# Deferred head normalisation and its order against the early output-projection fillers

A Trainium2 kernel in Tile, reviewed for correctness before it was run.

## The reference

~~~python
import math
import jax, jax.numpy as jnp
from jax import lax
import numpy as np
D_MODEL = 1024
BATCH = 1
SEQ = 1024
DEPTH = 1
HEAD_DIM = 64
DIFF_HEADS = 4
DIFF_WIDTH = DIFF_HEADS * 2 * HEAD_DIM
NSA_HEADS = 8
NSA_KV_HEADS = 2
NSA_GROUP = NSA_HEADS // NSA_KV_HEADS
NSA_WIDTH = NSA_HEADS * HEAD_DIM
NSA_KV_WIDTH = NSA_KV_HEADS * HEAD_DIM
CMP_BLOCK = 32
CMP_STRIDE = 16
CMP_HIDDEN = 128
SEL_BLOCK = 64
SEL_TOPN = 16
WINDOW = 512
N_GATES = 3 * NSA_HEADS
Q_BLOCK = 128
SEL_Q_BLOCK = 32
MIX_WIDTH = DIFF_WIDTH + NSA_WIDTH
D_FF = -(-8 * D_MODEL // (3 * 256)) * 256
N_ALIBI = DIFF_HEADS + NSA_HEADS
LN_EPS = 1e-5
RMS_EPS = 1e-5
NEG_INF = -1e30
DEEPNORM_ALPHA = (2.0 * DEPTH) ** 0.25
DEEPNORM_BETA = (8.0 * DEPTH) ** -0.25
OFF_DQ = 0
OFF_DK = OFF_DQ + DIFF_WIDTH
OFF_DV = OFF_DK + DIFF_WIDTH
OFF_NQ = OFF_DV + DIFF_WIDTH
OFF_CK = OFF_NQ + NSA_WIDTH
OFF_CV = OFF_CK + NSA_KV_WIDTH
OFF_SK = OFF_CV + NSA_KV_WIDTH
OFF_SV = OFF_SK + NSA_KV_WIDTH
OFF_WK = OFF_SV + NSA_KV_WIDTH
OFF_WV = OFF_WK + NSA_KV_WIDTH
OFF_G = OFF_WV + NSA_KV_WIDTH
N_IN = OFF_G + N_GATES
kernel_name = "hybrid_diffattn_nsa_alibi_deepnorm"
def lambda_init(layer_idx):
    return 0.8 - 0.6 * math.exp(-0.3 * layer_idx)
def alibi_slopes():
    return jnp.asarray(2.0 ** (-8.0 * (np.arange(N_ALIBI) + 1) / N_ALIBI), dtype=jnp.float32)
def layer_norm(x, g, b):
    xf = x.astype(jnp.float32)
    mu = xf.mean(-1, keepdims=True)
    var = jnp.square(xf - mu).mean(-1, keepdims=True)
    return ((xf - mu) * lax.rsqrt(var + LN_EPS) * g.astype(jnp.float32) + b.astype(jnp.float32)).astype(x.dtype)
def rms_norm(x, g):
    xf = x.astype(jnp.float32)
    return (xf * lax.rsqrt(jnp.mean(xf * xf, -1, keepdims=True) + RMS_EPS) * g.astype(jnp.float32)).astype(x.dtype)
def masked_softmax(s, mask):
    s = jnp.where(mask, s.astype(jnp.float32), NEG_INF)
    return jax.nn.softmax(s, axis=-1) * mask
def diff_attention(q, k, v, lq1, lk1, lq2, lk2, subln_g, slopes, lam_init):
    B, T = q.shape[0], q.shape[1]
    dt = v.dtype
    f32 = jnp.float32
    lam = (jnp.exp(jnp.sum(lq1.astype(f32) * lk1.astype(f32)))
           - jnp.exp(jnp.sum(lq2.astype(f32) * lk2.astype(f32))) + lam_init)
    scale = HEAD_DIM ** -0.5
    nq = T // Q_BLOCK
    qb = q.reshape(B, nq, Q_BLOCK, DIFF_HEADS, 2, HEAD_DIM).swapaxes(0, 1)
    kpos = jnp.arange(T)
    def block(args):
        qi, q_blk = args
        qpos = qi * Q_BLOCK + jnp.arange(Q_BLOCK)
        dist = (qpos[:, None] - kpos[None, :]).astype(f32)
        s = jnp.einsum('bqhcd,bkhcd->bhcqk', q_blk, k).astype(f32) * scale
        s = s - slopes[None, :, None, None, None] * dist
        p = masked_softmax(s, dist >= 0)
        a = p[:, :, 0] - lam * p[:, :, 1]
        return jnp.einsum('bhqk,bkhe->bqhe', a.astype(dt), v)
    o = lax.map(block, (jnp.arange(nq), qb))
    o = o.swapaxes(0, 1).reshape(B, T, DIFF_HEADS, 2 * HEAD_DIM)
    o = (rms_norm(o, subln_g).astype(jnp.float32) * (1.0 - lam_init)).astype(dt)
    return o.reshape(B, T, DIFF_WIDTH)
def compress_kv(kv, pe, w1, w2):
    B, T = kv.shape[0], kv.shape[1]
    n_cmp = (T - CMP_BLOCK) // CMP_STRIDE + 1
    idx = jnp.arange(n_cmp)[:, None] * CMP_STRIDE + jnp.arange(CMP_BLOCK)[None, :]
    blk = kv[:, idx] + pe[None, None, :, None, :]
    blk = jnp.moveaxis(blk, 3, 2).reshape(B, n_cmp, NSA_KV_HEADS, CMP_BLOCK * HEAD_DIM)
    return jax.nn.gelu(blk @ w1) @ w2
def nsa_attention(q, ck, cv, sk, sv, wk, wv, gates, pe_k, w1_k, w2_k, pe_v, w1_v, w2_v, slopes):
    B, T = q.shape[0], q.shape[1]
    dt = q.dtype
    f32 = jnp.float32
    G, Hg = NSA_KV_HEADS, NSA_GROUP
    scale = HEAD_DIM ** -0.5
    t = jnp.arange(T)
    kc = compress_kv(ck, pe_k, w1_k, w2_k)
    vc = compress_kv(cv, pe_v, w1_v, w2_v)
    n_cmp = kc.shape[1]
    cmp_start = jnp.arange(n_cmp) * CMP_STRIDE
    mask_c = (cmp_start + CMP_BLOCK - 1)[None, :] <= t[:, None]
    s_c = jnp.einsum('btghd,bngd->btghn', q, kc) * scale
    p_cmp = masked_softmax(s_c, mask_c[None, :, None, None, :])
    o_cmp = jnp.einsum('btghn,bngd->btghd', p_cmp.astype(dt), vc)
    n_sel = T // SEL_BLOCK
    sel_start = jnp.arange(n_sel) * SEL_BLOCK
    overlap = ((cmp_start[:, None] <= sel_start[None, :] + SEL_BLOCK - 1)
               & (cmp_start[:, None] + CMP_BLOCK - 1 >= sel_start[None, :])).astype(f32)
    imp = jnp.einsum('btghn,ns->btgs', p_cmp, overlap)
    cur = t // SEL_BLOCK
    blk = jnp.arange(n_sel)
    forced = (blk[None, :] == 0) | (blk[None, :] == cur[:, None]) | (blk[None, :] == cur[:, None] - 1)
    future = blk[None, :] > cur[:, None]
    imp = jnp.where(forced[None, :, None, :], jnp.inf,
                    jnp.where(future[None, :, None, :], -jnp.inf, imp))
    top_n = min(SEL_TOPN, n_sel)
    _, sel_idx = lax.top_k(imp, top_n)
    ks_blk = sk.reshape(B, n_sel, SEL_BLOCK, G, HEAD_DIM).transpose(0, 3, 1, 2, 4)
    vs_blk = sv.reshape(B, n_sel, SEL_BLOCK, G, HEAD_DIM).transpose(0, 3, 1, 2, 4)
    nqc = T // SEL_Q_BLOCK
    qc = q.reshape(B, nqc, SEL_Q_BLOCK, G, Hg, HEAD_DIM).swapaxes(0, 1)
    ic = sel_idx.reshape(B, nqc, SEL_Q_BLOCK, G, top_n).swapaxes(0, 1)
    b_ix = jnp.arange(B)[:, None, None, None]
    g_ix = jnp.arange(G)[None, None, :, None]
    n_keys = top_n * SEL_BLOCK
    def sel_block(args):
        ci, q_blk, i_blk = args
        kg = ks_blk[b_ix, g_ix, i_blk].reshape(B, SEL_Q_BLOCK, G, n_keys, HEAD_DIM)
        vg = vs_blk[b_ix, g_ix, i_blk].reshape(B, SEL_Q_BLOCK, G, n_keys, HEAD_DIM)
        qpos = ci * SEL_Q_BLOCK + jnp.arange(SEL_Q_BLOCK)
        kpos = (i_blk[..., None] * SEL_BLOCK + jnp.arange(SEL_BLOCK)).reshape(B, SEL_Q_BLOCK, G, n_keys)
        dist = (qpos[None, :, None, None] - kpos).astype(f32)
        s = jnp.einsum('bqghd,bqgkd->bqghk', q_blk, kg).astype(f32) * scale
        s = s - slopes[None, None, :, :, None] * dist[:, :, :, None, :]
        p = masked_softmax(s, (dist >= 0)[:, :, :, None, :])
        return jnp.einsum('bqghk,bqgkd->bqghd', p.astype(dt), vg)
    o_sel = lax.map(sel_block, (jnp.arange(nqc), qc, ic))
    o_sel = o_sel.swapaxes(0, 1).reshape(B, T, G, Hg, HEAD_DIM)
    kwp = jnp.pad(wk, ((0, 0), (WINDOW, 0), (0, 0), (0, 0)))
    vwp = jnp.pad(wv, ((0, 0), (WINDOW, 0), (0, 0), (0, 0)))
    nq = T // Q_BLOCK
    qb = q.reshape(B, nq, Q_BLOCK, G, Hg, HEAD_DIM).swapaxes(0, 1)
    span = WINDOW + Q_BLOCK
    def win_block(args):
        qi, q_blk = args
        start = qi * Q_BLOCK
        kblk = lax.dynamic_slice_in_dim(kwp, start, span, axis=1)
        vblk = lax.dynamic_slice_in_dim(vwp, start, span, axis=1)
        qpos = start + jnp.arange(Q_BLOCK)
        kpos = start - WINDOW + jnp.arange(span)
        dist_i = qpos[:, None] - kpos[None, :]
        mask = (dist_i >= 0) & (dist_i < WINDOW) & (kpos >= 0)[None, :]
        dist = dist_i.astype(f32)
        s = jnp.einsum('bqghd,bkgd->bqghk', q_blk, kblk).astype(f32) * scale
        s = s - slopes[None, None, :, :, None] * dist[None, :, None, None, :]
        p = masked_softmax(s, mask[None, :, None, None, :])
        return jnp.einsum('bqghk,bkgd->bqghd', p.astype(dt), vblk)
    o_win = lax.map(win_block, (jnp.arange(nq), qb))
    o_win = o_win.swapaxes(0, 1).reshape(B, T, G, Hg, HEAD_DIM)
    o = gates[..., 0:1] * o_cmp + gates[..., 1:2] * o_sel + gates[..., 2:3] * o_win
    return o.reshape(B, T, NSA_WIDTH)
def setup_inputs(seed: int = 0) -> dict:
    key = jax.random.key(seed)
    ks = jax.random.split(key, 24)
    f32 = jnp.float32
    nrm = lambda k, shape, s: jax.random.normal(k, shape, f32) * s
    L = DEPTH
    col_scale = np.ones((N_IN,), np.float32)
    col_scale[OFF_DV:OFF_DV + DIFF_WIDTH] = DEEPNORM_BETA
    for off in (OFF_CV, OFF_SV, OFF_WV):
        col_scale[off:off + NSA_KV_WIDTH] = DEEPNORM_BETA
    w_in = nrm(ks[1], (L, D_MODEL, N_IN), D_MODEL ** -0.5) * jnp.asarray(col_scale)
    return {
        "x": nrm(ks[0], (BATCH, SEQ, D_MODEL), 1.0),
        "w_in": w_in,
        "diff_lq1": nrm(ks[2], (L, HEAD_DIM), 0.1),
        "diff_lk1": nrm(ks[3], (L, HEAD_DIM), 0.1),
        "diff_lq2": nrm(ks[4], (L, HEAD_DIM), 0.1),
        "diff_lk2": nrm(ks[5], (L, HEAD_DIM), 0.1),
        "diff_subln_g": 1.0 + nrm(ks[6], (L, 2 * HEAD_DIM), 0.02),
        "cmp_pe_k": nrm(ks[7], (L, CMP_BLOCK, HEAD_DIM), 0.02),
        "cmp_w1_k": nrm(ks[8], (L, CMP_BLOCK * HEAD_DIM, CMP_HIDDEN), (CMP_BLOCK * HEAD_DIM) ** -0.5),
        "cmp_w2_k": nrm(ks[9], (L, CMP_HIDDEN, HEAD_DIM), CMP_HIDDEN ** -0.5),
        "cmp_pe_v": nrm(ks[10], (L, CMP_BLOCK, HEAD_DIM), 0.02),
        "cmp_w1_v": nrm(ks[11], (L, CMP_BLOCK * HEAD_DIM, CMP_HIDDEN), (CMP_BLOCK * HEAD_DIM) ** -0.5),
        "cmp_w2_v": nrm(ks[12], (L, CMP_HIDDEN, HEAD_DIM), CMP_HIDDEN ** -0.5),
        "w_out": nrm(ks[13], (L, MIX_WIDTH, D_MODEL), MIX_WIDTH ** -0.5 * DEEPNORM_BETA),
        "ln1_g": 1.0 + nrm(ks[14], (L, D_MODEL), 0.02),
        "ln1_b": nrm(ks[15], (L, D_MODEL), 0.02),
        "w_gate": nrm(ks[16], (L, D_MODEL, D_FF), D_MODEL ** -0.5),
        "w_up": nrm(ks[17], (L, D_MODEL, D_FF), D_MODEL ** -0.5),
        "w_down": nrm(ks[18], (L, D_FF, D_MODEL), D_FF ** -0.5 * DEEPNORM_BETA),
        "ln2_g": 1.0 + nrm(ks[19], (L, D_MODEL), 0.02),
        "ln2_b": nrm(ks[20], (L, D_MODEL), 0.02),
    }
def reference(x, w_in, diff_lq1, diff_lk1, diff_lq2, diff_lk2, diff_subln_g,
              cmp_pe_k, cmp_w1_k, cmp_w2_k, cmp_pe_v, cmp_w1_v, cmp_w2_v,
              w_out, ln1_g, ln1_b, w_gate, w_up, w_down, ln2_g, ln2_b):
    B, T, _ = x.shape
    slopes = alibi_slopes()
    diff_slopes = slopes[:DIFF_HEADS]
    nsa_slopes = slopes[DIFF_HEADS:].reshape(NSA_KV_HEADS, NSA_GROUP)
    for l in range(DEPTH):
        h = x @ w_in[l]
        dq = h[..., OFF_DQ:OFF_DK].reshape(B, T, DIFF_HEADS, 2, HEAD_DIM)
        dk = h[..., OFF_DK:OFF_DV].reshape(B, T, DIFF_HEADS, 2, HEAD_DIM)
        dv = h[..., OFF_DV:OFF_NQ].reshape(B, T, DIFF_HEADS, 2 * HEAD_DIM)
        nq = h[..., OFF_NQ:OFF_CK].reshape(B, T, NSA_KV_HEADS, NSA_GROUP, HEAD_DIM)
        kv = lambda o: h[..., o:o + NSA_KV_WIDTH].reshape(B, T, NSA_KV_HEADS, HEAD_DIM)
        gates = jax.nn.sigmoid(h[..., OFF_G:N_IN].reshape(B, T, NSA_KV_HEADS, NSA_GROUP, 3))
        o_diff = diff_attention(dq, dk, dv, diff_lq1[l], diff_lk1[l], diff_lq2[l], diff_lk2[l],
                                diff_subln_g[l], diff_slopes, lambda_init(l))
        o_nsa = nsa_attention(nq, kv(OFF_CK), kv(OFF_CV), kv(OFF_SK), kv(OFF_SV), kv(OFF_WK), kv(OFF_WV),
                              gates, cmp_pe_k[l], cmp_w1_k[l], cmp_w2_k[l],
                              cmp_pe_v[l], cmp_w1_v[l], cmp_w2_v[l], nsa_slopes)
        mix = jnp.concatenate([o_diff, o_nsa], axis=-1) @ w_out[l]
        x = layer_norm(DEEPNORM_ALPHA * x + mix, ln1_g[l], ln1_b[l])
        ffn = (jax.nn.silu(x @ w_gate[l]) * (x @ w_up[l])) @ w_down[l]
        x = layer_norm(DEEPNORM_ALPHA * x + ffn, ln2_g[l], ln2_b[l])
    return x
_drawn_inputs = setup_inputs
def setup_inputs(seed=0):
    import zlib
    import numpy as np
    out = dict(_drawn_inputs(seed))
    spreads = {}
    factors = {'diff_lk2': 5.802,
     'diff_subln_g': 8.0,
     'cmp_pe_k': 8.0,
     'cmp_w1_k': 6.856,
     'cmp_w2_k': 6.579,
     'cmp_pe_v': 8.0,
     'cmp_w1_v': 2.935,
     'ln1_g': 2.759,
     'ln1_b': 2.766,
     'ln2_g': 2.836,
     'ln2_b': 2.95}
    for name, (base, spread) in spreads.items():
        noise = np.random.default_rng([zlib.crc32(name.encode()), seed]).standard_normal(out[name].shape)
        drawn = base * np.exp(spread * noise) if base else spread * noise
        out[name] = __import__('jax').numpy.asarray(drawn.astype(out[name].dtype))
    for name, factor in factors.items():
        out[name] = (out[name] * factor).astype(out[name].dtype)
    return out
~~~

## The kernel before

This version produced NaN or inf:

~~~text
NonfiniteError: mix_d_69 has 16384 nan elements, 25%
~~~

Parts that the change does not touch are left out, as marked.

~~~python
import math
from contextlib import ExitStack
import numpy as np
import concourse.bass as bass
import concourse.tile as tile
from concourse import mybir
from concourse.masks import make_identity
from concourse._compat import with_exitstack
F32 = mybir.dt.float32
F32R = mybir.dt.float32r
AF = mybir.ActivationFunctionType
ALU = mybir.AluOpType
AX = mybir.AxisListType
P = 128
T = 1024
DM = 1024
NB = T // P
KT = DM // P
DFF = 2816
NF = DFF // P
NCMP = 63
WIN_BLOCKS = 5
AHEAD = 1.25
LOOK = 1
BACK_LATER = 60
FILL_LATER = 2000
BIG = 1.0e30
ALPHA = float(np.float32(2.0 ** 0.25))
LAM_INIT = 0.8 - 0.6 * math.exp(-0.3 * 0)
SLOPES = [float(v) for v in (2.0 ** (-8.0 * (np.arange(12) + 1) / 12)).astype(np.float32)]
EPS = 1e-5
@with_exitstack
def layer_kernel(ctx: ExitStack, tc: tile.TileContext, xT, x, w_t, w_vg, w_dv, lam_in, subln,
                 pe, w1, w2, w_out, ln1, w_gate, w_up, w_down, ln2, out):
    nc = tc.nc
    const = ctx.enter_context(tc.tile_pool(name="const", bufs=1))
    big = ctx.enter_context(tc.tile_pool(name="big", bufs=8))
    slots = ctx.enter_context(tc.tile_pool(name="slots", bufs=1))
    psum = ctx.enter_context(tc.tile_pool(name="psum", bufs=1, space=bass.MemoryType.PSUM))
    dram = ctx.enter_context(tc.tile_pool(name="dram", bufs=1, space=bass.MemoryType.DRAM))
    def ps_s():
        return psum.tile([P, 512], F32, tag="S", name="psS", bufs=2)
    def ps_t():
        return psum.tile([P, 512], F32, tag="T", name="psT", bufs=3)
    def ps_o():
        return psum.tile([P, 512], F32, tag="O", name="psO", bufs=1)
    def ps_m():
        return psum.tile([P, 512], F32, tag="M", name="psM", bufs=2)
    def slot(n, dt=F32R):
        return slots.tile([P, 1024], dt, tag=f"slot{n}", name=f"slot{n}", bufs=1)
    def w_tile(dt=F32R):
        return slots.tile([P, 1024], dt, tag="w", name="w", bufs=5)
    mix_d = dram.tile([NB, P, KT, P], F32, name="mix_d")
    wo_d = dram.tile([2, 4, P, 1024], F32, name="wo_d")
    x1_d = dram.tile([NB, P, DM], F32, name="x1_d")
    a_d = dram.tile([NF // 2, 7, P, 512], F32, name="a_d")
    t_d = dram.tile([NF // 2, 7, P, 512], F32, name="t_d")
# ... lines 58 to 78 left out
    def big_tile(dt=F32R):
        return big.tile([P, 2, 1024], dt, tag="big", name="big")
    def big_tiles():
        t = big_tile()
        return [t[:, 0, :], t[:, 1, :]]
    def mm3(acc, ah, al, bh, bl, first, last, more=False):
        nc.tensor.matmul(acc, lhsT=ah, rhs=bh, start=first, stop=False, skip_group_check=more)
        nc.tensor.matmul(acc, lhsT=ah, rhs=bl, start=False, stop=False, skip_group_check=more)
        nc.tensor.matmul(acc, lhsT=al, rhs=bh, start=False, stop=last, skip_group_check=more)
    ident = const.tile([P, P], F32, name="ident")
    make_identity(nc, ident)
    mhalf = const.tile([P, 8], F32, name="mhalf")
# ... lines 91 to 102 left out
    with ExitStack() as ctx_a:
        pa = ctx_a.enter_context(tc.tile_pool(name="pa", bufs=1))
        def small(shape, tag, bufs, dt=F32):
            return pa.tile(shape, dt, tag=tag, name=tag, bufs=bufs)
        def proj_rows(parts, n, i, ps):
            for wh, wl, k0, nk in parts:
                for kk in range(nk):
                    k = k0 + kk
                    mm3(ps[:, :n], *x_at(k, i * P, P), wh[:, kk * n:(kk + 1) * n], wl[:, kk * n:(kk + 1) * n],
                        k == 0, k == KT - 1)
                    yield 0.33
        def move(dst, src):
            nc.sync.dma_start(dst.bitcast(F32), src.bitcast(F32))
# ... lines 116 to 131 left out
        w2s = const.tile([P, 2, 64], F32, name="w2s")
        pes = const.tile([P, 2, 16], F32, name="pes")
        kcc = [const.tile([P, 64], F32R, name=f"kcc{g}") for g in range(2)]
        vcc = [const.tile([P, P], F32R, name=f"vcc{g}") for g in range(2)]
# ... lines 136 to 192 left out
        dsel = pa.tile([P, 1024], F32, tag="dsel", name="dsel", bufs=1)
        dwin = pa.tile([P, 640], F32, tag="dwin", name="dwin", bufs=1)
        qscale = pa.tile([P, 12], F32, tag="qscale", name="qscale", bufs=1)
        valid = pa.tile([P, 8], F32, tag="valid", name="valid", bufs=1)
        lam = pa.tile([P, 4], F32, tag="lam", name="lam", bufs=1)
        g08 = pa.tile([P, 1], F32, tag="g08", name="g08", bufs=1)
        gates = pa.tile([P, 8, 24], F32, tag="gates", name="gates", bufs=1)
# ... lines 200 to 232 left out
        def scores(q, k, k0, width, dist, slope, m, t):
            n = (width + 511) // 512
            w = width // n
            for h in range(n):
                ps = ps_s()
                ks = slice(k0 + h * w, k0 + (h + 1) * w)
                nc.tensor.matmul(ps[:, :w], lhsT=q[0], rhs=k[:, ks], start=True, stop=False)
                nc.tensor.matmul(ps[:, :w], lhsT=q[1], rhs=k[:, ks], start=False, stop=True)
                if h == 0 and n == 2:
                    m0 = pa.tile([P, 1], F32, tag="m0", name="m0", bufs=4)
# ... lines 243 to 246 left out
        def t_tiles(width):
            if width <= 512:
                t = pa.tile([P, 1024], F32, tag="t", name="t", bufs=6)
                return [t[:, 0:512], t[:, 512:1024]]
            return [pa.tile([P, 1024], F32, tag="t", name="t", bufs=6) for _ in range(2)]
        def exps(t, width, m, r):
            nc.scalar.activation(t[:, :width], t[:, :width], AF.Exp, bias=m, scale=-1.0, accum_out=r)
        def pt_tile():
            return pa.tile([P, 1024], F32R, tag="pt", name="pt", bufs=3)
# ... lines 256 to 267 left out
        def nsa_units(p, qt, K, V):
# ... lines 269 to 272 left out
            def cmp_front(hf):
                pc = pa.tile([P, 2, 4, 64], F32, tag="pc", name="pc", bufs=2)
                ps = ps_s()
                for a in range(2):
                    for i4 in range(4):
                        q = q_of(qt, hf * 4 + i4, a)
                        o = ps[:, (a * 4 + i4) * 64:(a * 4 + i4 + 1) * 64]
                        nc.tensor.matmul(o, lhsT=q[0], rhs=kcc[g], start=True, stop=False)
                        nc.tensor.matmul(o, lhsT=q[1], rhs=kcc[g], start=False, stop=True)
                st = small([P, 3, 2, 4], "cst", 2)
                nc.scalar.copy(pc.rearrange("p a i n -> p (a i n)"), ps)
# ... lines 284 to 295 left out
            def make(i, kind):
# ... lines 297 to 300 left out
                def front():
# ... lines 302 to 305 left out
                    r = small([P, 2], "r", 4)
                    ts.extend(t_tiles(width))
                    for a in range(2):
                        scores(q_of(qt, i, a), K[kind], j0 * P, width, dist, sl[a], m[:, a:a + 1], ts[a])
# ... lines 310 to 315 left out
                def back(fill):
                    if kind == 0:
                        state["po"] = po = ps_o()
                        ptc = transposed([state[i // 4][:, a, i % 4, :] for a in range(2)], rows=64)
                        nc.tensor.matmul(po[:, :256], lhsT=vcc[g], rhs=ptc[:, 0, :256], start=True, stop=False)
                    po = state["po"]
                    for jj in range(0, nb, 2):
                        js = range(jj, min(jj + 2, nb))
                        pt = transposed([ts[a][:, j * P:(j + 1) * P] for j in js for a in range(2)])
                        for n, j in enumerate(js):
                            v = V[kind][:, (j0 + j) * P:(j0 + j + 1) * P]
                            last = kind == 1 and j == nb - 1
                            nc.tensor.matmul(po[:, :256], lhsT=v, rhs=pt[:, 0, n * 256:(n + 1) * 256],
                                             start=False, stop=False)
                            nc.tensor.matmul(po[:, :256], lhsT=v, rhs=pt[:, 1, n * 256:(n + 1) * 256],
                                             start=False, stop=last)
                        fill((jj + len(js)) / nb)
                    if kind == 1:
# ... lines 334 to 339 left out
            return [make(i, kind) for i in range(NB) for kind in range(2)]
        late = []
        def diff_units(h, qt, kd, V):
            slope = SLOPES[h]
            state = {}
            def make(i):
# ... lines 346 to 348 left out
                def front():
# ... lines 350 to 352 left out
                    r0, r1 = state["r0", hf][:, i4:i4 + 1], small([P, 1], "r1", 4)
                    ts.extend(t_tiles(width))
                    for c in range(2):
                        scores(q_of(qt, i, c), kd[c], 0, width, dsel[:, 1024 - width:], slope, m[:, c:c + 1], ts[c])
# ... lines 357 to 364 left out
                def back(fill):
# ... lines 366 to 370 left out
                    for j4 in range(0, i + 1, 4):
                        js = range(j4, min(j4 + 4, i + 1))
                        pt = transposed([ts[0][:, j * P:(j + 1) * P] for j in js])
                        for n, j in enumerate(js):
                            v = V[j // 2][:, (j % 2) * 512 + (h % 2) * 256:(j % 2) * 512 + (h % 2 + 1) * 256]
                            nc.tensor.matmul(po[:, :256], lhsT=pt[:, 0, n * P:(n + 1) * P], rhs=v,
                                             start=(j == 0), stop=False)
                            nc.tensor.matmul(po[:, :256], lhsT=pt[:, 1, n * P:(n + 1) * P], rhs=v,
                                             start=False, stop=(j == i))
                        fill((j4 + len(js)) / (i + 1))
                    tmp = small([P, P], "ms", 2)
# ... lines 382 to 384 left out
                    if i4 == 3:
                        late.append(lambda: finish(orow, ss, state["r0", hf]))
                def finish(orow, ss, r0):
                    nc.vector.tensor_mul(r0, r0, r0)
# ... lines 389 to 391 left out
                    nc.vector.tensor_mul(orow, orow, ss.unsqueeze(2).to_broadcast([P, 4, P]))
                    tp = ps_t()
                    for n in range(4):
                        nc.tensor.transpose(tp[:, n * P:(n + 1) * P], orow[:, n, :], ident)
                    for n in range(2):
                        md = small([P, 256], "tmp", 3)
                        nc.scalar.activation(md, tp[:, n * 256:(n + 1) * 256], AF.Copy, scale=g08)
                        b = hf * 4 + n * 2
                        nc.sync.dma_start(mix_d[b:b + 2, :, h, :].rearrange("i p t -> p i t"),
                                          md.rearrange("p (i t) -> p i t", t=P))
                return front, back, 2.0 * (i + 1) + 1
            return [make(i) for i in range(NB)]
        def proj_steps(w, hf, done):
            ps = ps_m()
            for k in range(KT):
                ks = slice(k * P, (k + 1) * P)
                mm3(ps, w[0][:, ks], w[1][:, ks], *x_at(k, hf * 512, 512), k == 0, k == KT - 1)
                yield 0.65
            done(hf, ps)
        def k_fill(n, where, out, halves=(0, 1)):
            def steps():
                if 0 in halves:
                    out.extend([slot(m) for m in where])
                    out.append(load_split(w_t[n], *w_tiles(), l_eng="pool", pieces=2))
                for hf in halves:
                    yield from proj_steps(out[2], hf, evac_k(out))
            return steps, 5.2 * len(halves)
        def q_tile():
            return pa.tile([P, 1024], F32R, tag="q", name="q", bufs=4)
        def q_fill(n, hf, qt, tiles=w_tiles):
            def steps():
                if hf == 0:
                    qt.append(load_split(w_t[n], *tiles(), l_eng="pool", pieces=2))
                w = qt[0]
                def done(_, ps):
                    q = [q_tile() for _ in range(2)]
                    evac_q(q, qscale[:, n - 4:n - 3], ps)
                    qt.append(q)
                yield from proj_steps(w, hf, done)
            return steps, 5.2
        def dv_fill(pair, where, out, blocks):
            def steps():
                parts = [(*load_split(w_dv[pair, :, kk, :], *w_tiles(), l_eng="pool", pieces=2), 4 * kk, 4) for kk in range(2)]
                for i in blocks:
                    if i % 2 == 0:
                        out.append(slot(where[i // 2]))
                    ps = ps_m()
                    yield from proj_rows(parts, 256, i, ps)
                    dst = out[i // 2][:, (i % 2) * 512:(i % 2 + 1) * 512].rearrange("p (h s e) -> p h s e", h=2, s=2)
                    split(ps[:, :256].rearrange("p (h e) -> p h e", h=2), dst[:, :, 0, :], dst[:, :, 1, :])
            return steps, 2.61 * len(blocks)
        acc, wo, lnp = [None] * NB, {}, []
        def wo_fill(nh):
            def steps():
                for kp in range(KT // 2):
                    wo[nh, kp] = load_split_here(wo_d[nh, kp], *big_tiles(), l_eng="pool", order=(0, 1))
                yield 0.0
            return steps, 0.0
        mix_rows = {}
        def out_start(i):
            acc[i] = slot((8, 9, 10, 11, 4, 2, 3, 5)[i], F32)
            nc.sync.dma_start(acc[i], x[i * P:(i + 1) * P, :])
            mix_rows[i] = load_split_here(mix_d[i].rearrange("p k t -> p (k t)"), *w_tiles(), order=(1, 0))
        def out_half(i, nh, ps):
            m = mix_rows[i]
            cs = slice(nh * 512, (nh + 1) * 512)
            for k in (4, 5, 6, 7, 0, 1, 2, 3):
                ks = slice(k * P, (k + 1) * P)
                ws = slice((k % 2) * 512, (k % 2 + 1) * 512)
                w = wo[nh, k // 2]
                mm3(ps, m[0][:, ks], m[1][:, ks], w[0][:, ws], w[1][:, ws], k == 4, k == 3)
                yield 0.65
            nc.vector.scalar_tensor_tensor(acc[i][:, cs], acc[i][:, cs], ALPHA, ps, op0=ALU.mult, op1=ALU.add)
        def norm1(i, **kw):
            layer_norm(acc[i], **kw)
            nc.sync.dma_start(x1_d[i], acc[i])
        def out_fill(i, normed):
            def steps():
                out_start(i)
                for nh in range(2):
                    yield from out_half(i, nh, ps_m())
                if normed:
                    norm1(i)
            return steps, 10.4
        def norm_params(src):
            lnp[:] = [slot(0, F32), slot(1, F32)]
            for n in range(2):
                nc.sync.dma_start(lnp[n], src[n].unsqueeze(0).to_broadcast([P, DM]))
        def layer_norm(y, store=None, vector_only=False, st=None):
            if st is None:
                st = norm_stats(y, None, 1)
            norm_stats(y, st, 0)
            mv = const.tile([P, 4], F32, tag="mv", name="mv", bufs=2)
            nc.vector.bn_aggr(mv[:, 0:2], st)
            rsqrt(mv[:, 2:3], mv[:, 1:2], 1.0)
            if vector_only:
                for hf in range(2):
                    cs = slice(hf * 512, (hf + 1) * 512)
                    nc.vector.scalar_tensor_tensor(y[:, cs], y[:, cs], mv[:, 0:1], lnp[0][:, cs],
                                                   op0=ALU.subtract, op1=ALU.mult)
                    nc.vector.scalar_tensor_tensor(y[:, cs], y[:, cs], mv[:, 2:3], lnp[1][:, cs],
                                                   op0=ALU.mult, op1=ALU.add)
                    if store is not None:
                        nc.sync.dma_start(store[:, cs], y[:, cs])
                return
            nc.vector.tensor_scalar(mv[:, 3:4], mv[:, 0:1], mv[:, 2:3], -1.0, op0=ALU.mult, op1=ALU.mult)
            nc.scalar.activation(y, y, AF.Identity, bias=mv[:, 3:4], scale=mv[:, 2:3])
            nc.gpsimd.tensor_mul(y, y, lnp[0])
            nc.vector.tensor_add(y, y, lnp[1])
            if store is not None:
                nc.sync.dma_start(store, y)
        def norm_stats(y, st, hf):
            if st is None:
                st = const.tile([P, 2, 6], F32, tag="st", name="st", bufs=4)
            nc.vector.bn_stats(st[:, hf, :], y[:, hf * 512:(hf + 1) * 512])
            return st
        def ln_fill(rows):
            def steps():
                norm_params(ln1)
                for i in rows:
                    norm1(i)
                yield 0.0
            return steps, 0.0
        def t_tile(dt=F32R):
            return pa.tile([P, 1024], dt, tag="t", name="t", bufs=6)
        w3 = [load_split(w_t[0], *w_tiles(), pieces=2)]
        load_x(0, 0, 2)
        w3.append(load_split(w_t[1], *w_tiles(), land=slot(8, F32), l_eng="pool", pieces=2))
        w3.append(load_split(w_t[2], t_tile(), t_tile(), land=slot(9, F32), l_eng="pool", pieces=2))
        for hf in range(2):
            for kp in range(KT // 2):
                if hf or kp:
                    load_x(hf, kp)
        nc.sync.dma_start(w2s, w2)
        nc.sync.dma_start(pes, pe)
        masks()
        for nh in range(2):
            nc.sync.dma_start(wo_d[nh], w_out[nh])
        A = [[t_tile(F32) for _ in range(2)] for _ in range(2)]
        K = [[slot(0), slot(1)], []]
        evacs = (evac_c(A[0]), evac_c(A[1]), evac_k(K[0]))
        for hf in range(2):
            ps3 = [f() for f in (ps_s, ps_m, ps_t)]
            for k in range(KT):
                ks = slice(k * P, (k + 1) * P)
                for n in range(3):
                    mm3(ps3[n], w3[n][0][:, ks], w3[n][1][:, ks], *x_at(k, hf * 512, 512), k == 0, k == KT - 1)
            for n in range(3):
                evacs[n](hf, ps3[n])
        qn = [[] for _ in range(4)]
        qd = [[] for _ in range(4)]
        kd = [[] for _ in range(4)]
        vd = [[], []]
        first_q = q_fill(4, 0, qn[0], lambda: [q_tile(), q_tile()])[0]()
        next(first_q)
        parts = []
        for k0, nk in ((0, 3), (3, 3), (6, 2)):
            n = nk * 280
            hi, lo = (t_tile(), t_tile()) if k0 else (pt_tile(), pt_tile())
            load_split(w_vg[:, k0 * 280:k0 * 280 + n], hi, lo, n)
            parts.append((hi, lo, k0, nk))
        for _ in first_q:
            pass
        gelu = [compress(c, A[c]) for c in range(2)]
        V = [[slot(n) for n in sl] for sl in ((2, 3), (4, 5))]
        for i in range(NB):
            if i == 3:
                for c in range(2):
                    compress_out(c, gelu[c])
            ps = ps_t()
            for _ in proj_rows(parts, 280, i, ps):
                pass
            for n in range(4):
                kind, g = divmod(n, 2)
                dst = V[kind][g][:, i * P:(i + 1) * P]
                split(ps[:, n * 64:(n + 1) * 64], dst[:, 0:64], dst[:, 64:128])
            nc.scalar.activation(gates[:, i, :], ps[:, 256:280], AF.Exp, scale=-1.0)
        nc.vector.tensor_scalar(gates, gates, 1.0, None, op0=ALU.add)
        nc.vector.reciprocal(gates, gates)
        for h in range(8):
            nc.vector.tensor_mul(gates[:, :, 3 * h], gates[:, :, 3 * h], valid)
        def nsa(p):
            return lambda: nsa_units(p, qn[p], K[p // 2], [V[0][p // 2], V[1][p // 2]])
        made = {}
        def diff(h, first=0, last=NB):
            def f():
                if h not in made:
                    made[h] = diff_units(h, qd[h], kd[h], vd[h // 2])
                return made[h][first:last]
            return f
        def qf(p, hf):
            return q_fill(4 + p, hf, qn[p])
        def kf(hf):
            return k_fill(3, (6, 7), K[1], (hf,))
        def qdf(h, hf, tiles=w_tiles):
            return q_fill(8 + 2 * h, hf, qd[h], tiles)
        def kdf(h, hf):
            return k_fill(9 + 2 * h, ((0, 1), (2, 4))[h % 2], kd[h], (hf,))
        def dvf(pair, blocks):
            return dv_fill(pair, ((8, 9, 10, 11), (6, 7, 3, 5))[pair], vd[pair], blocks)
        phases = [
            (nsa(0), [qf(0, 1), kf(0), qf(1, 0), kf(1)], 1, 0),
            (nsa(1), [qf(1, 1), dvf(0, range(8)), qf(2, 0)], 1, 0),
            (nsa(2), [qf(2, 1), kdf(0, 0), qf(3, 0), kdf(0, 1)], 1, 0),
            (nsa(3), [qf(3, 1), kdf(1, 0), qdf(0, 0), kdf(1, 1)], 1, 0),
            (diff(0), [qdf(0, 1), dvf(1, range(4)), qdf(1, 0)], 1, 0),
            (diff(1), [qdf(1, 1), dvf(1, range(4, 8)), kdf(2, 0), kdf(2, 1), qdf(2, 0)], 1, 0),
            (diff(2, 0, 4), [kdf(3, 0), kdf(3, 1), qdf(3, 0)], 0, 0),
            (diff(3, 0, 4), [qdf(2, 1)], 0, 0),
            (diff(2, 4), [wo_fill(0), qdf(3, 1), wo_fill(1), out_fill(0, False), out_fill(1, False)], 0, 0),
            (diff(3, 4), [ln_fill((0, 1)), out_fill(2, True), out_fill(3, True)], 0, 0),
        ]
        pending = []
        def finish_unit(pump):
            held = late[:]
            late.clear()
            if pending:
                back, base, size = pending.pop(0)
                tc.cur_priority += BACK_LATER
                back(lambda part: pump and pump(base + part * size))
                tc.cur_priority -= BACK_LATER
            for f in held:
                f()
        for make, fillers, due, after in phases:
            units = make()
            total = sum(u[2] for u in units[:-1])
            due_cost = sum(f[1] for f in fillers[:due])
            rate = sum(f[1] for f in fillers) / total if after == 0 else sum(f[1] for f in fillers[due:]) / (total - after)
            queue = [f[0] for f in fillers]
            run = {"gen": None, "spent": 0.0, "closed": 0}
            def pump(at, first=0):
                if after:
                    goal = due_cost * min(1.0, at / after) + max(0.0, at - after) * rate
                else:
                    goal = at * rate * AHEAD
                while run["spent"] < goal or run["closed"] < first:
                    if run["gen"] is None:
                        if not queue:
                            return
                        run["gen"] = queue.pop(0)()
                    tc.cur_priority += FILL_LATER
                    c = next(run["gen"], None)
                    tc.cur_priority -= FILL_LATER
                    if c is None:
                        run["gen"] = None
                        run["closed"] += 1
                    else:
                        run["spent"] += c
            at = 0.0
            for n, (front, back, cost) in enumerate(units):
                if n == len(units) // 2:
                    pump(0, due)
                front()
                pending.append((back, at, cost))
                if len(pending) > LOOK:
                    finish_unit(pump)
                at += cost
            pump(1e9, 99)
            pending = [(p[0], 0.0, 0.0) for p in pending]
        while pending or late:
            finish_unit(None)
    x_work = ExitStack()
    pb = x_work.enter_context(tc.tile_pool(name="pb", bufs=1, reuse_waits="tile"))
    LO, HI = slice(0, 512), slice(512, 1024)
    def x_tile(name):
        return [pb.tile([P, 4, 512], F32R, tag=name, name=name)]
    def x_big():
        return [big_tile().rearrange("p a (b n) -> p (a b) n", n=512)]
    def x_slots(n):
        return [w_tile().rearrange("p (k n) -> p k n", n=512) for _ in range(n)]
    X = {n: (x_tile(f"x{n}h"), x_tile(f"x{n}l")) for n in ("11", "21")}
    def x_put(name, i, rows):
        tp = ps_t()
        for k in range(4):
            nc.tensor.transpose(tp[:, k * P:(k + 1) * P], rows[:, k * P:(k + 1) * P], ident)
        src = tp.rearrange("p (k t) -> p k t", t=P)
        h, l = X[name]
        n = 4 // len(h)
        cs = slice((i % 4) * P, (i % 4 + 1) * P)
        for j in range(len(h)):
            split(src[:, j * n:(j + 1) * n], h[j][:, :, cs], l[j][:, :, cs])
    def half_tile(n):
        return pb.tile([P, 512], F32, tag=f"half{n}", name=f"half{n}")
    def x_sums(i):
        b11, b21 = acc[i - 4][:, LO], acc[i - 4][:, HI]
        b12, b22 = acc[i][:, LO], acc[i][:, HI]
        t3, t2 = half_tile(2 * (i % 2)), half_tile(2 * (i % 2) + 1)
        nc.vector.tensor_sub(b11, b12, b11)
        nc.vector.tensor_sub(t3, b22, b12)
        x_put("T3", i, t3)
        nc.vector.tensor_sub(t2, b22, b11)
        x_put("T2", i, t2)
        nc.vector.tensor_sub(b21, b21, t2)
    def out_half_now(i, nh, ps):
        for _ in out_half(i, nh, ps):
            pass
    for i in (4, 5):
        out_start(i)
    for i in range(4):
        x_put("11", i, acc[i][:, LO])
        x_put("21", i, acc[i][:, HI])
        if i == 2:
            for nh in range(2):
                out_half_now(4, nh, ps_s())
            norm1(4)
    for n in ("T3", "T2"):
        X[n] = (x_tile(f"x{n}h"), x_tile(f"x{n}l"))
    for nh in range(2):
        out_half_now(5, nh, ps_m())
    x_sums(4)
    norm1(5)
    for i in (6, 7):
        out_start(i)
        out_half_now(i, 0, ps_s())
    x_sums(5)
    X["22"] = (x_big(), x_big())
    out_half_now(6, 1, ps_m())
    norm1(6)
    for i in (4, 5):
        x_put("22", i, acc[i][:, HI])
    out_half_now(7, 1, ps_m())
    x_sums(6)
    norm1(7, vector_only=True)
    x_put("22", 6, acc[6][:, HI])
    turns = {"banks": 0, "gate": 0}
    def banks():
        turns["banks"] += 1
        return [ps_s(), ps_s(), ps_m(), ps_m()] if turns["banks"] % 2 else [ps_o(), ps_t(), ps_t(), ps_t()]
    def product(bank, op, name, more=False):
        for k in range(4):
            n = 4 // len(X[name][0])
            bh, bl = (t[k // n][:, k % n, :] for t in X[name])
            ks = slice(k * P, (k + 1) * P)
            mm3(bank, op[0][:, ks], op[1][:, ks], bh, bl, not more and k == 0, k == 3, more)
    def one_op(n, src):
        t = slot(n)
        split(src, t[:, LO], t[:, HI])
        return t[:, LO], t[:, HI]
    def two_ops(raw):
        t = big_tiles()
        split(raw, *t)
        return [[v[:, part] for v in t] for part in (LO, HI)]
    def gate_up(u, w, f, sa):
        raw1, raw2 = slot((6, 7)[u % 2], F32), slot(0, F32) if u % 2 else w_tile(F32)
        nc.sync.dma_start(raw1, w[f])
        nc.sync.dma_start(raw2, w[f + 1])
        a11, a12, a21, a22 = raw1[:, LO], raw1[:, HI], raw2[:, LO], raw2[:, HI]
        c11, c12, c21, u_ = banks()
        places = (5, 10, 9) if u == 1 else (4, 2, 3)
        o11, o12 = two_ops(raw1)
        product(c11, o11, "11")
        nc.scalar.copy(sa, c11)
        product(c11, o12, "21", True)
        yield c11
        sb, sc = half_tile(2), half_tile(3)
        nc.vector.tensor_sub(a21, a11, a21)
        o3 = one_op(places[0], a21)
        yield
        nc.vector.tensor_sub(a21, a22, a21)
        nc.vector.tensor_add(a11, a21, a11)
        nc.vector.tensor_sub(a12, a12, a21)
        o1, o4 = two_ops(raw1)
        o2 = one_op(places[1], a21)
        o22 = one_op(places[2], a22)
        product(c21, o3, "T3")
        nc.scalar.copy(sb, c21)
        product(c12, o1, "T1")
        nc.scalar.copy(sc, c12)
        nc.gpsimd.tensor_add(sb, sb, sc)
        product(c12, o4, "22", True)
        product(u_, o2, "T2")
        nc.vector.tensor_add(sa, u_, sa)
        nc.gpsimd.tensor_add(sb, sb, sa)
        nc.vector.tensor_add(sc, c12, sa)
        product(c21, o22, "T4", True)
        nc.vector.tensor_add(sa, c21, sa)
        yield (c11, sc), (sa, sb)
    def gate_tile():
        turns["gate"] += 1
        return slot((1, 8, 5)[(turns["gate"] - 1) % 3], F32)
    def down_weights(p):
        f1, f2 = slot(11, F32), slot(9, F32)
        nc.sync.dma_start(f1, w_down[2 * p])
        nc.sync.dma_start(f2, w_down[2 * p + 1])
        for n, t in ((0, f1[:, LO]), (1, f2[:, LO]), (2, f2[:, HI])):
            nc.sync.dma_start(t_d[p, n], t)
        nc.vector.tensor_sub(f1[:, HI], f2[:, HI], f1[:, HI])
        nc.vector.tensor_add(f1[:, LO], f1[:, HI], f1[:, LO])
        nc.vector.tensor_sub(f2[:, HI], f2[:, HI], f1[:, LO])
        nc.vector.tensor_sub(f2[:, LO], f2[:, LO], f1[:, LO])
        for n, t in ((1, f2[:, HI]), (2, f1[:, LO]), (3, f1[:, HI]), (4, f2[:, LO])):
            nc.sync.dma_start(t_d[p, 2 + n], t)
    def hidden_operands(p, g):
        a11, a21, a12, a22 = g[0][:, LO], g[0][:, HI], g[1][:, LO], g[1][:, HI]
        q0, q1 = slot(10, F32), slot(11, F32)
        nc.sync.dma_start(a_d[p, 0], a11)
        nc.sync.dma_start(a_d[p, 1], a12)
        nc.sync.dma_start(a_d[p, 2], a22)
        nc.vector.tensor_sub(a21, a11, a21)
        nc.vector.tensor_sub(q0[:, LO], a22, a21)
        nc.vector.tensor_add(q0[:, HI], q0[:, LO], a11)
        nc.vector.tensor_sub(q1[:, LO], a12, q0[:, LO])
        for n, t in ((3, a21), (2, q0[:, LO]), (1, q0[:, HI]), (4, q1[:, LO])):
            nc.sync.dma_start(a_d[p, 2 + n], t)
    for p in range(NF // 2):
        f = 2 * p
        g = [gate_tile() for _ in range(2)]
        gate, up = gate_up(f, w_gate, f, half_tile(0)), gate_up(f + 1, w_up, f, half_tile(1))
        next(gate)
        if p == 0:
            x_sums(7)
            X["T1"] = (x_big(), x_big())
            next(up)
        next(gate)
        if p == 0:
            for i in range(4, 8):
                x_put("T1", i, acc[i - 4][:, LO])
            x_put("22", 7, acc[7][:, HI])
            X["T4"] = (x_slots(2), x_slots(2))
            for i in range(4):
                x_put("T4", i, acc[i][:, HI])
        for t, cs in zip(g, next(gate)):
            for c, part in zip(cs, (LO, HI)):
# ... lines 815 to 827 left out
    pc = ctx.enter_context(tc.tile_pool(name="pc", bufs=1, reuse_waits="tile"))
    A_AT = {1: 0, 2: 1, 4: 2, 5: 3, 6: 4, 7: 5, 3: 6}
    B_AT = {1: 0, 2: 1, 3: 2, 5: 3, 6: 4, 7: 5, 4: 6}
# ... lines 831 to 834 left out
    def down_operand(n, p, where):
        op = big_tile() if where == "big" else pc.tile([P, 2, 1024], F32R, tag="op", name="op", bufs=9)
# ... lines 837 to 844 left out
    NP = NF // 2
    def down(n, bs, more=False):
        for p in range(NP):
            op = down_operand(n, p, place())
# ... lines 849 to 884 left out
    for p in range(NP):
        op = down_operand(7, p, "op")
        for j in range(4):
            mm_down(bs[j], op, j, p == 0, p == NP - 1, False)
        ops.append(down_operand(4, p, "big" if p < 8 else "op"))
    st = []
# ... lines 891 to 897 left out
    for j in range(4):
        for p, op in enumerate(ops):
            mm_down(bs[j], op, j, p == 0, p == NP - 1, False)
        dst = acc[j + 4][:, LO]
        nc.vector.tensor_add(dst, dst, bs[j])
# ... lines 903 to 905 left out
def _layout(inputs):
# ... lines 907 to 909 left out
    OFF_DQ, OFF_DK, OFF_DV, OFF_NQ = 0, 512, 1024, 1536
    OFF_CK, OFF_CV, OFF_SK, OFF_SV, OFF_WK, OFF_WV, OFF_G = 2048, 2176, 2304, 2432, 2560, 2688, 2816
# ... lines 912 to 943 left out
def kernel(**inputs):
    import concourse.bacc as _bacc
    from concourse.bass_utils import run_bass_kernel_spmd as _run
    nc = _bacc.Bacc("TRN2", target_bir_lowering=False, num_devices=1)
    arrays, args = {}, []
    for name, a in _layout(inputs).items():
        a = np.ascontiguousarray(a)
        arrays[f"in_{name}_dram"] = a
        args.append(nc.dram_tensor(f"in_{name}_dram", a.shape, mybir.dt.from_np(a.dtype), kind="ExternalInput").ap())
    args.append(nc.dram_tensor("out_0_dram", (T, DM), F32, kind="ExternalOutput").ap())
# ... lines 954 to 958 left out
~~~

## The change

The last step of a differential-attention half-head (RMS scale, transpose, store to `mix_d`) is deferred by one unit, so that its latency hides behind the next unit's work. The change keeps these deferred closures in a shared `held` list. A zero-cost filler, `held_fill()`, is queued just ahead of the first output-projection filler and drains that list, so every head's block is stored before `out_start` loads it. The filler removes the `FILL_LATER` offset, so the drained work keeps the priority of the surrounding back stage.

~~~diff
--- before.py
+++ after.py
@@ -588,8 +588,19 @@
         def kdf(h, hf):
             return k_fill(9 + 2 * h, ((0, 1), (2, 4))[h % 2], kd[h], (hf,))
         def dvf(pair, blocks):
             return dv_fill(pair, ((8, 9, 10, 11), (6, 7, 3, 5))[pair], vd[pair], blocks)
+        held = []
+        def finish_held():
+            while held:
+                held.pop(0)()
+        def held_fill():
+            def steps():
+                tc.cur_priority -= FILL_LATER
+                finish_held()
+                tc.cur_priority += FILL_LATER
+                yield 0.0
+            return steps, 0.0
         phases = [
             (nsa(0), [qf(0, 1), kf(0), qf(1, 0), kf(1)], 1, 0),
             (nsa(1), [qf(1, 1), dvf(0, range(8)), qf(2, 0)], 1, 0),
             (nsa(2), [qf(2, 1), kdf(0, 0), qf(3, 0), kdf(0, 1)], 1, 0),
@@ -597,22 +608,21 @@
             (diff(0), [qdf(0, 1), dvf(1, range(4)), qdf(1, 0)], 1, 0),
             (diff(1), [qdf(1, 1), dvf(1, range(4, 8)), kdf(2, 0), kdf(2, 1), qdf(2, 0)], 1, 0),
             (diff(2, 0, 4), [kdf(3, 0), kdf(3, 1), qdf(3, 0)], 0, 0),
             (diff(3, 0, 4), [qdf(2, 1)], 0, 0),
-            (diff(2, 4), [wo_fill(0), qdf(3, 1), wo_fill(1), out_fill(0, False), out_fill(1, False)], 0, 0),
+            (diff(2, 4), [wo_fill(0), qdf(3, 1), wo_fill(1), held_fill(), out_fill(0, False), out_fill(1, False)], 0, 0),
             (diff(3, 4), [ln_fill((0, 1)), out_fill(2, True), out_fill(3, True)], 0, 0),
         ]
         pending = []
         def finish_unit(pump):
-            held = late[:]
+            held.extend(late)
             late.clear()
             if pending:
                 back, base, size = pending.pop(0)
                 tc.cur_priority += BACK_LATER
                 back(lambda part: pump and pump(base + part * size))
                 tc.cur_priority -= BACK_LATER
-            for f in held:
-                f()
+            finish_held()
         for make, fillers, due, after in phases:
             units = make()
             total = sum(u[2] for u in units[:-1])
             due_cost = sum(f[1] for f in fillers[:due])
~~~

## The check

The check is the build for the chip, then a run in the instruction-level simulator with its race detector on. The run must end, and the outputs must be finite and agree with the reference within bounds. The ways it can end:

A. it passes
B. a data race: two accesses to the same memory (SBUF, PSUM or DRAM) that nothing orders, a PSUM bank conflict among them
C. a semaphore race: a wait that different increments can meet, or an increment or clear that is not ordered with a wait and can change what the wait sees
D. deadlock or hang: instructions wait on each other for ever, whether the build finds the cycle, the simulator stops, or the run times out
E. NaN or inf turns up in an output or on the way
F. wrong values: finite, but they differ from the reference by more than the check allows
G. a read of memory that was never written or still holds another tile's data, or an access out of bounds
H. the build refuses the kernel: no space, an operand or instruction that the hardware rules do not allow, or a check of the builder such as low-precision accumulation
I. the chip stops the program with an error

## The review, before the run

**The earlier NaN.** `out_start` loads `mix_d[i]` in halves, and a half of [128, 512] has 65536 elements. 16384 NaN is one of four 128x128 head blocks in the half with k = 0..3.

With `LOOK = 1`, `back(3,3)` runs after `front(2,4)`, in phase `diff(2, 4)`, and appends head 3's `finish` for hf 0 to `late`. The old code moved it to a local list and called it only after `back(2,4)`. The fills inside that back had already run `out_fill(0)`, so the load of `mix_d[0]` was traced before head 3's store.

**Does the filler run at the right time?** The unit costs are 11, 13, 15 and 17, so `total` = 39. Filler cost is 5.2 + 10.4 + 10.4 = 26, and the goal is `at` * 0.667 * 1.25 = 0.833 * `at`.
- Unit 0 runs `back(3,3)` with base 0 and size 0. The goal is 0, `0.0 < 0.0` is false and `first` is 0, so nothing is pumped too early.
- Unit 1 executes `held.extend(late)` first, so `held` contains head 3's closure. Then `back(2,4)` fills at 4/5: `at` = 8.8 and the goal is 7.33.
- The pump runs `wo_fill(0)`, `qdf(3,1)` (spent 5.2), `wo_fill(1)`, `held_fill`, then `out_fill(0)`. The store is now traced before the load, and Tile tracks the dependency through the `mix_d` tile.

**Other heads and rows.**
- Head 2, hf 0 finishes at unit (3,1). Heads 0 and 1 finish by the early units of `diff(2, 0, 4)`.
- Rows 1 to 3 need only hf 0.
- Rows 4 to 7 are loaded after `while pending or late`. Its last pass has no pending unit, moves `late` to `held` and drains it.
- `held` is empty after every `finish_unit`, so the loop condition need not test it. Each closure is popped once, so none runs twice.

**Python scope.** `finish_unit` no longer assigns `held`, so it uses the enclosing list. The closure captures its own `orow`, `ss` and `state`. The priority subtraction and addition are balanced before the `yield`.

**Slots and deadlock; this deserves the least trust.** `finish` now takes a `T` bank and two `tmp` tiles between two groups of `back(2,4)`.
- At a fill, `pt` has already been consumed, and no filler generator is half open when `held_fill` runs. In PSUM only `po` stays live, in tag `O`, which `finish` does not use.
- The transposes go to a different PSUM bank, so they do not disturb `po`'s accumulation group.
- The inputs of `finish` come from work no later than `back(3,3)`. Moving it earlier releases `orow`, `ss` and `r0` sooner.
- `out_fill(0)` now waits for this store, but `finish` needs nothing from the `M` or `w` tiles that `out_fill` takes. No cycle appears. The previous version already got through the build.

**Storage reuse around the early projection.**
- Rows 0 to 3 take slots 8 to 11, which held `vd[0]`, last read by `back(1,7)`.
- `ln_fill` takes slots 0 and 1 (`kd[2]`) after `front(2,7)`.
- `wo` uses eight `big` tiles. The first four can replace the hf 0 half of x, which `qdf(3,1)` does not read; the last four follow `qdf(3,1)`.
- `qdf(3,1)` needs two `q` tiles, which head 3's hf 0 queries free after `front(3,3)`.

**Later code, not reached by the failing run.**
- `X["22"]` is first written after `out_half_now(7, 0, ...)`, when the four `wo[0, *]` tiles are dead.
- `T4` uses four `w` tiles and `raw2` the fifth.
- At p = 0, `up` names three `T` tiles but writes only its `O` bank before the `x_put` calls, so those still get `T` slots.
- The sums match Winograd's form. `b21 - t2` is the negated T4, and its product is added.

**Numerics.** `out_half` starts at k == 4 and stops at k == 3, matching its loop order. No arithmetic changes.

Remaining risk is in the omitted helpers and in the tail that the failing run never reached.

A 0.82, B 0.03, C 0.01, D 0.04, E 0.03, F 0.03, G 0.02, H 0.01, I 0.01

Forecast: A

## The result

The version passed the check.

## Why

**What the earlier run decides.** The version before the change stopped on "mix_d_69 has 16384 nan elements, 25%". A head block is 128 by 128 = 16384 elements, so one block of the data read was missing and three were there. The simulator fills unwritten memory with NaN, so this points to a read before a write rather than to bad arithmetic.

The code names the block. `back(3,3)` runs in the first unit of `(diff(2, 4), ...)`, because `LOOK = 1`. There `late.append(lambda: finish(...))` queues head 3's store for blocks 0 to 3. In the next unit the old `held = late[:]` moved that closure to a local list and called it only after `back(2,4)`. The fills inside that back had already started `out_fill(0, False)`, which loads `mix_d[0]`. Dependencies follow the order in which the code issues accesses, so a load issued before the store cannot wait for it.

**Why the new order holds.** Three lines act together.
- `held.extend(late)` comes before `back(...)`, so head 3's closure is in the shared list when the first fill of `back(2,4)` pumps.
- `held_fill()` stands before `out_fill(0, False)` in the queue, and the queue is popped from the front.
- `pending = [(p[0], 0.0, 0.0) for p in pending]` gives `back(3,3)` base and size 0, so its goal is 0 and no filler starts before the closure exists.

The first fill of `back(2,4)` is at 4/5 of 11 = 8.8. The rate is 26 / 39 and `AHEAD` is 1.25, so the goal is 7.33. `qdf(3,1)` brings `spent` to 5.2; the drain follows; then `out_start(0)` loads. Store before load is now code order, and Tile orders the pair.

**Rows and later drains.** `out_fill` covers rows 0 to 3, which need only the `hf == 0` finishes. Rows 4 to 7 are loaded after `while pending or late`. Its last pass takes head 3's second closure from `late` and runs it through `finish_held()`.

**Slots.** `finish` now takes its `T` bank and two `tmp` tiles between two groups of `back(2,4)`. At a fill the current `pt` has been used, and the open accumulator `po` is presumably in tag `O`, as in `nsa_units`; the lines that allocate it in `diff_units` are left out. `finish` does not need the `M` or `w` tiles of `out_fill`, so the new dependency runs one way only. The pass confirms that no cycle arose.

**Priority.** `held_fill` subtracts `FILL_LATER` and adds it back before `yield 0.0`, so the pump's own subtraction stays balanced. This concerns scheduling; the dependency comes from code order.

**Slips that would break it (not run).**
- `held_fill()` after `out_fill(0, False)` restores the old order.
- `held = late[:]` kept inside `finish_unit` makes a local name again, and the filler drains another list.
- A filler for row 4 would load blocks whose second-half finishes have not been issued.

**Not settled.** The bodies of `load_split_here`, `transposed` and `split` are left out, so that the load comes in halves is inferred from the element count. No run separates the effect of the list from that of the filler or of the priority lines.

## On a chip

A store to `mix_d` and the load behind it are two DMAs, which the Trainium skill's page "DMA: Bandwidth & Descriptors" says are ordered only by a wait on the first one's completion; the pass shows that wait only in the simulator. DRAM that was never written need not hold NaN on a chip, so the old order might there give finite wrong values; no chip run is shown.

## The review in hindsight

The forecast was right, and the deciding step was tying 16384 elements to one head block and then following `late` through `back(3,3)` and `back(2,4)`. The pump arithmetic closed the main question the change raises. A goal of 0 in the first unit and 7.33 in the second puts the drain after the closure is made, and the queue order puts it before `out_start(0)`.

The review also tested the new place of `finish` against the `T`, `O`, `M` and `w` tags instead of stopping at the order of store and load. It used the fact that the earlier version already got through the build.

At least two statements are firmer than their ground: that `po` in `back(2,4)` is in tag `O`, and that `out_start` loads in halves, while the lines that allocate `po` in `diff_units` and the body of `load_split_here` are left out. The element count supports the second and the forecast does not depend on it. The part on later code was worth doing, since the failing run need not have reached it.

## What to carry to other kernels

When a generator interleaves producer and consumer code, write out the order in which the accesses are issued, with the real pump goals, and check that every deferred store is issued before the first load of the same blocks of the DRAM tile. A load issued too early gets no wait on the store, and if that memory was never written the simulator then shows NaN, in a share that can name the missing block. When a deferred list is drained from a second place, check that it is filled before that place can run, that each entry runs once, and that the last loop empties it.
